# A change to a kernel

A Trainium2 kernel in Tile. Each change is traced through the code before it is run; then its result is given, and at the end why.

## The inputs

From the reference program:

~~~python
D_MODEL = 1024
BATCH = 1
SEQ = 512
DEPTH = 1
GRID_W = 64
CTX_LEN = 256
NORM_EPS = 1e-6
RWKV_WIDTH = 1024
RWKV_HEAD = 64
RWKV_HEADS = RWKV_WIDTH // RWKV_HEAD
DECAY_LORA = 64
AAA_LORA = 64
GATE_LORA = 160
LNX_EPS = 64e-5
LRU_WIDTH = 1024
LRU_BLOCKS = 16
LRU_BLOCK = LRU_WIDTH // LRU_BLOCKS
CONV_W = 4
CONV_LEFT = 2
LRU_C = 8.0
N_EXPERTS = 64
TOP_K = 6
N_GROUPS = 8
TOPK_GROUPS = 4
EXPERT_FF = 256
SHARED_FF = 256
ROUTED_SCALE = 2.5
MOE_BLOCK = 128
OFF_R = 0
OFF_K = OFF_R + RWKV_WIDTH
OFF_V = OFF_K + RWKV_WIDTH
OFF_WD = OFF_V + RWKV_WIDTH
OFF_AD = OFF_WD + 2 * DECAY_LORA
OFF_GD = OFF_AD + 2 * AAA_LORA
RWKV_COLS = OFF_GD + GATE_LORA
OFF_LX = RWKV_COLS
OFF_LG = OFF_LX + LRU_WIDTH
OFF_GATE = OFF_LG + LRU_WIDTH
IN_COLS = OFF_GATE + 2 * D_MODEL
kernel_name = 'hybrid_rwkv7_rglru_moe_flow_block'
~~~

The reference program's inputs, by name, type and shape:

~~~text
x: float32 [1, 512, 1024]
c: float32 [1, 1024]
ctx: float32 [1, 256, 1024]
c_ctx: float32 [1024]
w_mod: float32 [1, 1024, 6144]
b_mod: float32 [1, 6144]
norm_g: float32 [1, 4, 1024]
w_in: float32 [1, 1024, 7584]
shift_mu: float32 [1, 2, 3488]
rw_w0: float32 [1, 2, 1024]
rw_w_up: float32 [1, 2, 64, 1024]
rw_a0: float32 [1, 2, 1024]
rw_a_up: float32 [1, 2, 64, 1024]
rw_g_up: float32 [1, 160, 1024]
rw_k_k: float32 [1, 1024]
rw_k_a: float32 [1, 1024]
rw_r_k: float32 [1, 16, 64]
rw_lnx: float32 [1, 2, 1024]
lru_conv_w: float32 [1, 4, 1024]
lru_conv_b: float32 [1, 1024]
lru_gate_w: float32 [1, 2, 2, 16, 64, 64]
lru_gate_b: float32 [1, 2, 2, 16, 64]
lru_l: float32 [1, 2, 1024]
w_branch_a: float32 [1, 1024, 1024]
w_branch_b: float32 [1, 1024, 1024]
w_out: float32 [1, 1024, 1024]
router_w: float32 [1, 1024, 64]
router_b: float32 [1, 64]
ex_w_gu: float32 [1, 64, 1024, 512]
ex_w_down: float32 [1, 64, 256, 1024]
sh_w_gu: float32 [1, 1024, 512]
sh_w_down: float32 [1, 256, 1024]
~~~

## The kernel

This version passes the check below. Parts that the changes do not touch are left out, as marked.

~~~python
import math
from contextlib import ExitStack
import concourse.bass as bass
import concourse.tile as tile
from concourse import mybir
F32 = mybir.dt.float32
F32R = mybir.dt.float32r
BF = mybir.dt.bfloat16
I32 = mybir.dt.int32
AF = mybir.ActivationFunctionType
ALU = mybir.AluOpType
AX = mybir.AxisListType
PSUM = bass.MemoryType.PSUM
DRAM = bass.MemoryType.DRAM
D = 1024
KC = 8
SEQ = 512
CTX = 256
TOK = SEQ + CTX
OFF_R, OFF_K, OFF_V, OFF_WD, OFF_AD, OFF_GD = 0, 1024, 2048, 3072, 3200, 3328
RWKV_COLS = 3488
NE = 64
TOPK = 6
TOPK_GROUPS = 4
FF = 256
ROUTED_SCALE = 2.5
NSTAT = 2
NBIG = 24
NBUF = 3
OFF_LX = 3488
OFF_LG = 4512
OFF_GATE = 5536
KAPPA = math.exp(-0.5)
EPS = 1e-6
LNX_EPS = 64e-5
LAT = slice(CTX, TOK)
ROWS = {}
_r = 0
for _n, _k in (("c", 8), ("c_ctx", 8), ("b_mod", 48), ("norm_g", 32), ("lru_l", 16), ("k_k", 8), ("k_a", 8),
               ("mu", 56), ("conv_w", 32), ("conv_b", 8), ("gate_b", 32),
               ("w0", 16), ("a0", 16), ("r_k", 8), ("lnx", 16)):
    ROWS[_n] = _r
    _r += _k
def body(tc, A, out, dbg=None, upto=99, lab=lambda s: None):
    nc = tc.nc
    V, S, G, T = nc.vector, nc.scalar, nc.gpsimd, nc.tensor
    dma = nc.sync.dma_start
    es = ExitStack()
    def dump(name, ap):
        if dbg and name in dbg:
            dma(dbg[name], ap)
    cp = es.enter_context(tc.tile_pool(name="consts", bufs=1))
    ps = {}
    def psum_phase(name, **bufs):
        if "es" in ps:
            ps["es"].close()
        if name is None:
            return
        ps["es"] = ExitStack()
        ps["pool"] = ps["es"].enter_context(tc.tile_pool(name=name, bufs=1, space=PSUM))
        ps["bufs"] = bufs
    def pst(tag, shape=(128, 2, 512)):
        return ps["pool"].tile(list(shape), F32, name=f"ps_{tag}", tag=tag, bufs=ps["bufs"][tag])
    psum_phase("psA", z=4)
    drp = es.enter_context(tc.tile_pool(name="drp", bufs=1, space=DRAM))
    lab("const")
    ident = cp.tile([128, 128], F32, name="ident")
    ones = cp.tile([128, 128], F32, name="bones")
    mask = cp.tile([128, 128], F32, name="mask")
    offd = cp.tile([128, 64], F32, name="offd")
    PT = cp.tile([128, 3, 128], F32, name="PT")
    cst = cp.tile([128, 4], F32, name="cst")
# ... lines 73 to 75 left out
    def prm(name, i, n=1, p=128):
        r = ROWS[name] + i
        return PT.rearrange("p a b -> p (a b)")[:p, r:r + n]
    with tc.tile_pool(name="init", bufs=1) as ip:
        jp = ip.tile([128, 128], F32, name="jp")
        G.iota(jp, pattern=[[1, 128]], base=0, channel_multiplier=-1, allow_small_or_imprecise_dtypes=True)
        V.tensor_scalar(ident, jp, 0.0, None, op0=ALU.is_equal)
        jm = ip.tile([128, 128], F32, name="jm")
# ... lines 84 to 91 left out
        cb = ip.tile([128, 64], F32, name="cb")
        G.iota(cb.rearrange("p (a b) -> p a b", b=16), pattern=[[16, 4], [0, 16]], base=0, channel_multiplier=0,
               allow_small_or_imprecise_dtypes=True)
        pm = ip.tile([128, 64], F32, name="pm")
        V.tensor_sub(pm, cb, jm[:, 0:64])
        cl = ip.tile([128, 64], F32, name="cl")
# ... lines 98 to 100 left out
        rows = ip.tile([128, 3, 128], F32, name="rows")
        V.memset(rows[:, 1, :], 0.0)
        V.memset(rows[:, 2, :], 0.0)
        def ld(name, src, n, i=0):
            r = ROWS[name] + i
            nc.scalar.dma_start(rows[r % 128:r % 128 + n, r // 128, :], src)
# ... lines 107 to 130 left out
        cT = ip.tile([128, 8, 32], F32, name="cT")
        V.memset(cT, 0.0)
        th = ip.tile([128, 16], F32, name="cth")
# ... lines 134 to 136 left out
        modT = cp.tile([128, 48, 2], F32, name="modT")
        def mod_round(r):
            pm_ = pst("z")
            for kc in range(KC):
                wm = wmp.tile([128, 2048], F32, name="wm")
# ... lines 142 to 145 left out
            ms = wmp.tile([128, 512], F32, name="ms")
# ... lines 147 to 153 left out
        with tc.tile_pool(name="wmp", bufs=2) as wmp:
# ... lines 155 to 157 left out
    G1 = cp.tile([128, 8, 2], F32, name="G1")
    V.scalar_tensor_tensor(G1, modT[:, 8:16, :], 1.0, prm("norm_g", 0, 8)[:, :, None].to_broadcast([128, 8, 2]),
                           op0=ALU.add, op1=ALU.mult)
    cmu = cp.tile([128, 28], F32, name="cmu")
    V.tensor_add(cmu, prm("mu", 0, 28), prm("mu", 28, 28))
    V.tensor_scalar(cmu, cmu, -1.0, 1.0, op0=ALU.mult, op1=ALU.add)
    lab("xnorm")
    xps = ExitStack()
    xp = xps.enter_context(tc.tile_pool(name="xp", bufs=1))
    xh = xp.tile([128, KC, TOK], F32R, name="xh")
    xl = xp.tile([128, KC, TOK], F32R, name="xl")
    with tc.tile_pool(name="xin", bufs=1) as xi, tc.tile_pool(name="xin2", bufs=2) as xi2:
        xt = xi.tile([128, 6, D], F32, name="xt")
        dma(xt[:, 0:2, :], A["ctx"][0].rearrange("(t p) d -> p t d", p=128))
        dma(xt[:, 2:6, :], A["x"][0].rearrange("(t p) d -> p t d", p=128))
        sq = xi.tile([128, D], F32, name="sq")
        ss = xi.tile([128, 6], F32, name="ss")
        for t in range(6):
            S.activation(sq, xt[:, t, :], AF.Square, accum_out=ss[:, t:t + 1])
        S.activation(ss, ss, AF.Sqrt, scale=1.0 / D, bias=cst[:, 0:1])
        V.reciprocal(ss, ss)
        for t in range(6):
            V.tensor_scalar(xt[:, t, :], xt[:, t, :], ss[:, t:t + 1], None, op0=ALU.mult)
        for kc in range(KC):
            pz = pst("z")
            for t in range(6):
                o = pz[:, 0, 256 + 128 * t:384 + 128 * t] if t < 2 else pz[:, 1, 128 * (t - 2):128 * (t - 1)]
                T.transpose(o, xt[:, t, 128 * kc:128 * kc + 128], ident)
            xm = xi2.tile([128, TOK], F32, name="xm")
            S.activation(xm[:, 0:CTX], pz[:, 0, 256:512], AF.Identity, scale=G1[:, kc, 1:2], bias=modT[:, kc, 1:2])
            S.activation(xm[:, LAT], pz[:, 1, :], AF.Identity, scale=G1[:, kc, 0:1], bias=modT[:, kc, 0:1])
            V.tensor_copy(xh[:, kc, :], xm)
            V.tensor_sub(xl[:, kc, :], xm, xh[:, kc, :])
            if dbg and "xm" in dbg:
                dma(dbg["xm"][:, kc, :], xm)
    wps = ExitStack()
    wp = wps.enter_context(tc.tile_pool(name="wp", bufs=2))
    def load_split(src, n=128):
        for kc in range(KC):
            if kc % 4 == 0:
                raw = wp.tile([128, 4, 128], F32, name="wraw", bufs=3)
                dma(raw[:, :, 0:n], src[512 * (kc // 4):512 * (kc // 4) + 512, :].rearrange("(k p) n -> p k n", p=128))
                wh = wp.tile([128, 4, 128], F32R, name="wh", bufs=3)
                wl = wp.tile([128, 4, 128], F32R, name="wl", bufs=3)
                S.activation(wh[:, :, 0:n], raw[:, :, 0:n], AF.Copy)
                V.tensor_sub(wl[:, :, 0:n], raw[:, :, 0:n], wh[:, :, 0:n])
            yield kc, wh[:, kc % 4, 0:n], wl[:, kc % 4, 0:n]
    def inproj(col, n=128, ctx=True, back="inproj-evac", zl=None, zc=None):
        lab(f'inproj:{col//128}')
        if zl is None:
            z = pst("z")
            zl, zc = z[:, 1, :], z[:, 0, 256:512]
        for kc, wh, wl in load_split(A["w_in"][0, :, col:col + n], n):
            for i, (w, x) in enumerate(((wh, xh), (wh, xl), (wl, xh))):
                st, sp = (kc == 0 and i == 0), (kc == KC - 1 and i == 2)
                T.matmul(zl[:n], w, x[:, kc, LAT], start=st, stop=sp)
                if ctx:
                    T.matmul(zc[:n], w, x[:, kc, 0:CTX], start=st, stop=sp)
        lab(back)
        return zl, zc
    zflat = lambda z: z.rearrange("p a b -> p (a b)")[:, 256:1024]
    yb_d = drp.tile([KC, 128, SEQ], F32, name="yb_d")
    def softplus_neg_l(lp):
        l = prm("lru_l", 0, 16)
        u = lp.tile([128, 16], F32, name="spu")
        nl = lp.tile([128, 16], F32, name="spn")
        V.tensor_scalar(nl, l, -1.0, None, op0=ALU.mult)
        V.tensor_tensor(u, l, nl, op=ALU.min)
        S.activation(u, u, AF.Exp)
        s = lp.tile([128, 16], F32, name="sps")
        V.tensor_scalar(s, u, 2.0, None, op0=ALU.add)
        V.reciprocal(s, s)
        V.tensor_mul(s, s, u)
        s2 = lp.tile([128, 16], F32, name="sps2")
        V.tensor_mul(s2, s, s)
        p = lp.tile([128, 16], F32, name="spp")
        V.tensor_scalar(p, s2, 1.0 / 17, 1.0 / 15, op0=ALU.mult, op1=ALU.add)
        for k in (13, 11, 9, 7, 5, 3, 1):
            V.tensor_mul(p, p, s2)
            V.tensor_scalar(p, p, 1.0 / k, None, op0=ALU.add)
        V.tensor_mul(p, p, s)
        V.tensor_scalar(nl, nl, 0.0, None, op0=ALU.max)
        sp = cp.tile([128, 16], F32, name="sp")
        V.scalar_tensor_tensor(sp, p, 2.0, nl, op0=ALU.mult, op1=ALU.add)
        return sp
    def seqview(t, d):
        c, l = t[:, 0:CTX], t[:, LAT]
        if d:
            c, l = c[:, ::-1], l[:, ::-1]
        return c, l.rearrange("p (c r) -> p r c", r=8)
    def lru():
        with tc.tile_pool(name="lru1", bufs=1) as l1, tc.tile_pool(name="lru2", bufs=1) as l2:
            sp = softplus_neg_l(l1)
            sp2 = l1.tile([128, 16], F32, name="sp2")
            V.tensor_scalar(sp2, sp, 2.0, None, op0=ALU.mult)
            spm4 = l1.tile([128, 16], F32, name="spm4")
            V.tensor_scalar(spm4, sp, -4.0, None, op0=ALU.mult)
            gb2 = l1.tile([128, 32], F32, name="gb2")
            V.tensor_scalar(gb2, prm("gate_b", 0, 32), 0.5, None, op0=ALU.mult)
            zx = l1.tile([128, 259 + 704], F32, name="zx")
# ... lines 258 to 260 left out
            for j in range(KC):
                gw = l2.tile([128, 4, 64], F32, name="gw", bufs=2)
# ... lines 263 to 267 left out
                xc = l2.tile([128, TOK], F32, name="xc")
# ... lines 269 to 278 left out
                for d in range(2):
                    tg = []
                    for g in range(2):
# ... lines 282 to 287 left out
                        t = l2.tile([128, TOK], F32, name=f"tg{g}")
# ... lines 289 to 292 left out
                    a0 = l2.tile([128, TOK], F32, name="a0")
                    S.activation(a0, t0, AF.Exp, scale=spm4[:, k:k + 1], bias=spm4[:, k:k + 1])
                    S.activation(t0, t0, AF.Tanh, scale=sp2[:, k:k + 1], bias=sp2[:, k:k + 1])
                    sq = l2.tile([128, TOK], F32, name="lsq")
# ... lines 297 to 300 left out
                    aq = l2.tile([128, TOK], F32, name="aq")
                    bq = l2.tile([128, TOK], F32, name="bq")
# ... lines 303 to 307 left out
                    hq = l2.tile([128, TOK], F32, name=f"hq{d}")
                    V.tensor_tensor_scan(hq, aq, bq, 0.0, op0=ALU.mult, op1=ALU.add)
                    hs.append(seqview(hq, d)[1])
                hsum = l2.tile([128, SEQ], F32, name="hsum")
# ... lines 312 to 315 left out
                q = l2.tile([128, SEQ], F32, name="gq")
# ... lines 317 to 321 left out
                yb = l2.tile([128, SEQ], F32, name="yb", bufs=2)
                V.scalar_tensor_tensor(yb, q, 0.5, hsum, op0=ALU.mult, op1=ALU.mult)
                dma(yb_d[j], yb)
                if dbg and "yb" in dbg:
                    dma(dbg["yb"][j], yb)
    ya_d = drp.tile([KC, 128, SEQ], F32, name="ya_d")
    def rwkv():
        psum_phase('psR', zl=2, zc=1, a=1, m=1, c=1, y=1)
        rs = ExitStack()
        r1 = rs.enter_context(tc.tile_pool(name="rw1", bufs=1))
        r2 = rs.enter_context(tc.tile_pool(name="rw2", bufs=2))
        dr2 = rs.enter_context(tc.tile_pool(name="rwd", bufs=2, space=DRAM))
        wdT = r1.tile([128, TOK], F32, name="wdT")
        adT = r1.tile([128, TOK], F32, name="adT")
        gdT = r1.tile([128, 2, SEQ], F32, name="gdT")
        rmask = r1.tile([128, 8, 64], BF, name="rmask")
        V.memset(rmask, 1.0)
        V.memset(rmask[:, :, 0:1], 0.0)
        hw0 = r1.tile([128, 32], F32, name="hw0")
        V.tensor_scalar(hw0, prm("w0", 0, 32), 0.5, None, op0=ALU.mult)
        hka = r1.tile([128, 8, 2], F32, name="hka")
        V.tensor_scalar(hka[:, :, 0], prm("k_a", 0, 8), 0.5, None, op0=ALU.mult)
        V.tensor_scalar(hka[:, :, 1], prm("k_a", 0, 8), -0.5, 1.0, op0=ALU.mult, op1=ALU.add)
        zp = r1.tile([128, 12, 66], F32, name="zp")
# ... lines 346 to 348 left out
        E = r1.tile([128, 8, 65], F32, name="E")
        V.memset(E[:, :, 0:1], 1.0)
        QL = r1.tile([64, 2, 16, 16], F32, name="QL")
        V.memset(QL[:, 1], 0.0)
        V.memset(QL[:, 1].rearrange("p a b -> p (a b)")[:, 0:256:17], 1.0)
        DD = r1.tile([128, 8, 2, 64], F32, name="DD")
        V.memset(DD, 0.0)
        def shifted(col, ti, dest, n=128, ctx=True):
            zl = pst("zl", (128, 512))
            zc = pst("zc", (128, 256)) if ctx else None
            inproj(col, n, ctx, zl=zl, zc=zc)
            zl = zl[:n]
            c0 = 0 if ctx else 4
            t3 = lambda ap: ap.rearrange("p (c t) -> p c t", t=64)
            S.activation(zp[:n, 4:12, 1:65], t3(zl), AF.Copy)
# ... lines 364 to 381 left out
        def rev(ap, d):
            return ap[:, ::-1] if d else ap
        def span(d, g):
            a = 256 * g if (g == 0 or d == 0) else 256 * (3 - g)
            return slice(a, a + 256)
        c3 = lambda ap: ap.rearrange("p (c t) -> p c t", t=64)
        def pair_vr(j, P):
            lab(f'pair_in:{j}')
            lw = r2.tile([128, 3, 128], F32, name="lw")
            lg = r2.tile([32, 128], F32, name="lg")
            cs = slice(128 * j, 128 * j + 128)
            dma(lw[:, 0, :], A["rw_w_up"][0].rearrange("d r c -> (d r) c")[:, cs])
            dma(lw[:, 1, :], A["rw_a_up"][0].rearrange("d r c -> (d r) c")[:, cs])
            dma(lw[:, 2, :], A["rw_g_up"][0, 0:128, cs])
            dma(lg, A["rw_g_up"][0, 128:160, cs])
            P["lw"], P["lg"] = lw, lg
            v = P["v"] = r2.tile([128, TOK], F32, name="zv")
            shifted(OFF_V + 128 * j, 16 + j, v)
            r = P["r"] = r2.tile([128, SEQ], F32, name="zr")
            shifted(OFF_R + 128 * j, j, r, ctx=False)
        def pair_k(j, P):
            k = P["k"] = r2.tile([128, TOK], F32, name="zk", bufs=1)
            shifted(OFF_K + 128 * j, 8 + j, k)
            lab(f'kk:{j}')
            kk = P["kk"] = r2.tile([128, TOK], F32, name="kk", bufs=1)
            sq = r1.tile([128, TOK], F32, name="ksq", tag="tmp")
            S.activation(sq, k, AF.Square, scale=prm("k_k", j))
            S.activation(kk, k, AF.Copy, scale=prm("k_k", j))
            z = pst("a")
            for t in range(6):
                T.matmul(z[:, 0, 2 * t:2 * t + 2], sq[:, 128 * t:128 * t + 128], ones[:, 0:128:64], start=True, stop=True)
            rn = r1.tile([128, 6, 2], F32, name="rn")
            V.tensor_scalar(rn, z[:, 0, 0:12].rearrange("p (a b) -> p a b", b=2), 1e-24, None, op0=ALU.max)
            S.activation(rn, rn, AF.Sqrt)
            V.reciprocal(rn, rn)
            for t in range(6):
                o = z[:, 0, 256 + 128 * t:384 + 128 * t] if t < 2 else z[:, 1, 128 * (t - 2):128 * (t - 1)]
                for h in range(2):
                    T.matmul(o[64 * h:64 * h + 64], rn[:, t, h:h + 1].to_broadcast([128, 64]), ident, start=True, stop=True,
                             tile_position=(0, 64 * h))
            V.tensor_tensor(kk, kk, zflat(z), op=ALU.mult)
            P["kds"] = r1.tile([128, SEQ], F32, name="kds")
            P["y"] = r1.tile([128, SEQ], F32, name="y")
        def prep(j, g, P):
            lab(f'lora+elem:{j}.{g}')
            Gd = {}
            z = pst("a")
            for w, x in ((0, wdT), (1, adT)):
                for d in range(2):
                    q = slice(64 * d, 64 * d + 64)
                    T.matmul(z[:, d, 256 * w:256 * w + 256], P["lw"][q, w, :], x[q, span(d, g)], start=True, stop=True,
                             tile_position=(64 * d, 0))
            cum = r1.tile([128, 2, 256], F32, name="cum")
            tha = r1.tile([128, 2, 256], F32, name="tha")
            for w, o in ((0, cum), (1, tha)):
                for d in range(2):
                    S.activation(rev(o[:, d, :], d), z[:, d, 256 * w:256 * w + 256], AF.Tanh, scale=0.5,
                                 bias=hw0[:, 16 * w + 8 * d + j:][:, 0:1])
            cf = cum.rearrange("p d t -> p (d t)")
            V.tensor_scalar(cf, cf, 1.0, None, op0=ALU.add)
            V.tensor_tensor_scan(cf, rmask.rearrange("p c t -> p (c t)"), cf, 0.0, op0=ALU.mult, op1=ALU.add)
            S.activation(E[:, :, 1:65], c3(cf), AF.Exp, scale=-KAPPA / 2)
            S.activation(cf, cf, AF.Exp, scale=KAPPA / 2)
            Ei = cum
            Pc = Gd["P"] = r2.tile([128, 2, 4], F32, name="Pc", bufs=3)
            V.tensor_copy(Pc, E[:, :, 64].rearrange("p (d c) -> p d c", d=2))
            aE = r1.tile([128, 2, 256], F32, name="aE")
            V.scalar_tensor_tensor(aE, tha, 1.0, Ei, op0=ALU.add, op1=ALU.mult)
            V.tensor_scalar(tha, tha, hka[:, j, 0:1], hka[:, j, 1:2], op0=ALU.mult, op1=ALU.add)
            AR = Gd["AR"] = r2.tile([128, 2, 4, 128], F32, name="AR", bufs=3)
            BK = r2.tile([128, 2, 4, 3, 64], F32, name="BK", bufs=1)
            for d in range(2):
                sl = span(d, g)
                kk, k = c3(rev(P["kk"][:, sl], d)), c3(rev(P["k"][:, sl], d))
                V.tensor_tensor(AR[:, d, :, 0:64], kk, E[:, 4 * d:4 * d + 4, 0:64], op=ALU.mult)
                V.scalar_tensor_tensor(BK[:, d, :, 1, :], kk, -0.5, c3(aE[:, d, :]), op0=ALU.mult, op1=ALU.mult)
                kd = tha[:, d, :]
                V.tensor_tensor(c3(kd), k, c3(kd), op=ALU.mult)
                V.tensor_tensor(BK[0:64, d, :, 0, :], c3(kd[0:64]), c3(Ei[0:64, d, :]), op=ALU.mult)
                V.tensor_tensor(BK[64:128, d, :, 2, :], c3(kd[64:128]), c3(Ei[64:128, d, :]), op=ALU.mult)
                if g:
                    ls = slice(sl.start - 256, sl.stop - 256)
                    V.tensor_tensor(AR[:, d, :, 64:128], c3(rev(P["r"][:, ls], d)), E[:, 4 * d:4 * d + 4, 1:65], op=ALU.mult)
                    o = rev(P["kds"][:, ls], d)
                    if g == 1:
                        G.tensor_scalar(o, kd, 1.0, None, op0=ALU.mult)
                    else:
                        G.tensor_tensor(o, o, kd, op=ALU.add)
            lab(f'A-stage:{j}.{g}')
            W = 128 if g else 64
            AM = Gd["AM"] = r2.tile([128, 2, 4, 2, W], F32, name="AM", bufs=3)
# ... lines 473 to 485 left out
            BKt = Gd["BKt"] = r2.tile([128, 2, 2, 4, 64], F32, name="BKt", bufs=3)
            UV = Gd["UV"] = r2.tile([128, 2, 4, 2, 64], F32, name="UV", bufs=3)
# ... lines 488 to 494 left out
            vb = r1.tile([128, 256], F32, name="vb")
            G.tensor_scalar(vb, P["v"][:, span(1, g)][:, ::-1], 1.0, None, op0=ALU.mult)
            pt = pst("a", (128, 2, 4, 64))
            for d in range(2):
                vs = vb if d else P["v"][:, span(0, g)]
                for i in range(4):
                    for h in range(2):
# ... lines 502 to 507 left out
            Ao = Gd["Ao"] = r2.tile([128, 4, 2, 64], F32, name="Ao")
            Dg = dr2.tile([2, 4, 4, 2, 16, 16], F32, name="Dg")
# ... lines 510 to 514 left out
                    dma(Dg[h, b].rearrange("i d s t -> s i d t"), AM[q, h, :, :, 16 * b:16 * b + 16])
            L = r1.tile([64, 16, 16], F32, name="L")
            dma(L, Dg.rearrange("h b i d s t -> (h b i d) s t"))
            lab(f'subst:{j}.{g}')
            Q1 = QL[:, 1]
            tmp = r1.tile([64, 15 * 15], F32, name="ltmp")
            for s in range(14, -1, -1):
                n = 15 - s
                tv = tmp[:, 0:n * n].rearrange("p (a b) -> p a b", b=n)
                V.tensor_tensor(tv, L[:, s, None, s + 1:16].to_broadcast([64, n, n]), Q1[:, s + 1:16, s + 1:16], op=ALU.mult)
                V.tensor_reduce(Q1[:, s + 1:16, s:s + 1], tv, axis=AX.X, op=ALU.add)
            G.tensor_scalar(QL[:, 0], Q1.rearrange("p c s -> p s c"), 1.0, None, op0=ALU.mult)
            Gd["Qg"] = Qg = dr2.tile([2, 4, 8, 2, 16, 16], F32, name="Qg")
            dma(Qg.rearrange("h b m x s c -> (h b m) (x s c)"), QL.rearrange("p x s c -> p (x s c)"))
            return Gd
        def merge16(j, g, Gd):
            lab(f'merge16:{j}.{g}')
            Ao, Qg = Gd["Ao"], Gd["Qg"]
            for h in range(2):
                for b in range(4):
                    q = slice(64 - 64 * h + 16 * b, 64 - 64 * h + 16 * b + 16)
                    dma(DD.rearrange("p m x c -> p (m x) c")[q, :, 16 * b:16 * b + 16],
                        Qg[h, b].rearrange("m x s c -> s (m x) c"))
            NT = r1.tile([128, 8, 64], F32, name="NT")
            Qf = Gd["Q"] = r2.tile([128, 8, 64], F32, name="Qf")
            def mm(lhs, rhs):
                pm = pst("m", (128, 8, 64))
                for m in range(8):
                    for h in range(2):
                        q = slice(64 * h, 64 * h + 64)
                        T.matmul(pm[q, m, :], lhs(q, m), rhs(q, m), start=True, stop=True, tile_position=(64 * h, 64 * h))
                return pm
            S.activation(NT, mm(lambda q, m: Ao[q, m // 2, m % 2, :], lambda q, m: DD[q, m, 1, :]), AF.Copy)
            for it in range(3):
                pm = mm(lambda q, m: NT[q, m, :], (lambda q, m: Qf[q, m, :]) if it else (lambda q, m: DD[q, m, 0, :]))
                V.tensor_tensor(Qf, pm, DD[:, :, 0, :], op=ALU.add)
        def chain(j, g, P, Gd, H):
            lab(f'chain:{j}.{g}')
            AR, AM, BKt, UV, Q, Pc = (Gd[k] for k in ("AR", "AM", "BKt", "UV", "Q", "P"))
            py = pst("y", (128, 2, 4, 64)) if g else None
            for i in range(4):
                ch = pst("c", (128, 8, 64))
                first = H is None
                X = r2.tile([128, 2, 64], F32, name="X")
                for d in range(2):
                    for h in range(2):
                        q, p = slice(64 * h, 64 * h + 64), slice(64 - 64 * h, 128 - 64 * h)
                        if not first:
                            T.matmul(ch[p, d, :], AR[q, d, i, 0:64], H[q, d, :], start=True, stop=False,
                                     tile_position=(64 * h, 64 - 64 * h))
                        T.matmul(ch[p, d, :], AM[q, h, i, d, 0:64], UV[q, d, i, h, :], start=first, stop=True,
                                 tile_position=(64 * h, 64 - 64 * h))
                V.tensor_copy(X, ch[:, 0:2, :])
                for d in range(2):
                    for h in range(2):
                        p = slice(64 - 64 * h, 128 - 64 * h)
                        T.matmul(ch[p, 2 + d, :], Q[p, 2 * i + d, :], X[p, d, :], start=True, stop=True,
                                 tile_position=(64 - 64 * h, 64 - 64 * h))
                V.tensor_copy(UV[64:128, :, i, 0, :], ch[64:128, 2:4, :])
                S.activation(UV[0:64, :, i, 1, :], ch[0:64, 2:4, :], AF.Copy)
                for d in range(2):
                    for h in range(2):
                        q = slice(64 * h, 64 * h + 64)
                        T.matmul(ch[q, 4 + d, :], BKt[:, h, d, i, :], UV[:, d, i, h, :], start=True, stop=True,
                                 tile_position=(0, 64 * h))
                Hn = r2.tile([128, 2, 64], F32, name="H")
                if not first:
                    HP = r2.tile([128, 2, 64], F32, name="HP")
                    G.tensor_tensor(HP, H, Pc[:, :, i:i + 1].to_broadcast([128, 2, 64]), op=ALU.mult)
                for d in range(2):
                    if first:
                        S.activation(Hn[:, d, :], ch[:, 4 + d, :], AF.Copy, scale=Pc[:, d, i:i + 1])
                    else:
                        V.scalar_tensor_tensor(Hn[:, d, :], ch[:, 4 + d, :], Pc[:, d, i:i + 1], HP[:, d, :],
                                               op0=ALU.mult, op1=ALU.add)
                if g:
                    for d in range(2):
                        for h in range(2):
                            q = slice(64 * h, 64 * h + 64)
                            T.matmul(py[q, d, i, :], H[q, d, :], AR[q, d, i, 64:128], start=True, stop=False,
                                     tile_position=(64 * h, 64 * h))
                            T.matmul(py[q, d, i, :], UV[:, d, i, h, :], AM[:, h, i, d, 64:128], start=False, stop=True,
                                     tile_position=(0, 64 * h))
                H = Hn
            if g:
                for d in range(2):
                    sl = span(d, g)
                    o = rev(P["y"][:, sl.start - 256:sl.stop - 256], d)
                    src = py[:, d].rearrange("p i t -> p (i t)")
                    if g == 1:
                        S.activation(o, src, AF.Copy)
                    else:
                        V.tensor_tensor(o, o, src, op=ALU.add)
            return H
        def post(j, P):
            lab(f'post:{j}')
            y = P["y"]
            if j == 1:
                dump("y1", y)
            z = pst("a")
            T.matmul(z[:, 0, :], ones, y, start=True, stop=True)
            V.scalar_tensor_tensor(y, z[:, 0, :], -1.0 / 64, y, op0=ALU.mult, op1=ALU.add)
            sq = r1.tile([128, SEQ], F32, name="ysq", tag="tmp")
            S.activation(sq, y, AF.Square)
            for t in range(4):
                T.matmul(z[:, 1, 2 * t:2 * t + 2], sq[:, 128 * t:128 * t + 128], ones[:, 0:128:64], start=True, stop=True)
            rs_ = r1.tile([128, 4, 2], F32, name="yrs")
            S.activation(rs_, z[:, 1, 0:8].rearrange("p (a b) -> p a b", b=2), AF.Sqrt, scale=1.0 / 64, bias=cst[:, 1:2])
            V.reciprocal(rs_, rs_)
            for t in range(4):
                for h in range(2):
                    T.matmul(z[64 * h:64 * h + 64, 0, 128 * t:128 * t + 128], rs_[:, t, h:h + 1].to_broadcast([128, 64]), ident,
                             start=True, stop=True, tile_position=(0, 64 * h))
            V.tensor_tensor(y, y, z[:, 0, :], op=ALU.mult)
            S.activation(y, y, AF.Identity, scale=prm("lnx", j), bias=prm("lnx", 8 + j))
            q = P["kds"]
            V.scalar_tensor_tensor(q, P["r"], prm("r_k", j), q, op0=ALU.mult, op1=ALU.mult)
            z2 = pst("a")
            T.matmul(z2[:, 0, :], ones, q, start=True, stop=True)
            T.matmul(z2[:, 1, :], P["lw"][:, 2, :], gdT[:, 0, :], start=True, stop=False)
            T.matmul(z2[:, 1, :], P["lg"], gdT[:32, 1, :], start=False, stop=True)
            V.tensor_tensor(q, P["v"][:, LAT], z2[:, 0, :], op=ALU.mult)
            G.tensor_tensor(y, y, q, op=ALU.add)
            ya = y
            V.tensor_tensor(ya, y, z2[:, 1, :], op=ALU.mult)
            dma(ya_d[j], ya)
            if dbg and "ya" in dbg:
                dma(dbg["ya"][j], ya)
        NG = 3 * KC
        Ps = [{} for _ in range(KC)]
        Gs = {}
        def s1(n):
            if n < NG:
                j, g = divmod(n, 3)
                if g == 0:
                    pair_k(j, Ps[j])
                Gs[n] = prep(j, g, Ps[j])
        pair_vr(0, Ps[0])
        s1(0)
        s1(1)
        merge16(0, 0, Gs[0])
        pair_vr(1, Ps[1])
        H = None
        for n in range(NG):
            j, g = divmod(n, 3)
            H = chain(j, g, Ps[j], Gs[n], H if g else None)
            if n + 1 < NG:
                merge16(*divmod(n + 1, 3), Gs[n + 1])
            if g == 2:
                post(j, Ps[j])
                if j + 2 < KC:
                    pair_vr(j + 2, Ps[j + 2])
            s1(n + 2)
            del Gs[n]
        rs.close()
    u_d = drp.tile([SEQ, D], F32, name="u_d")
    y_d = drp.tile([SEQ * TOPK, D], F32, name="y_d")
    def split(dst_h, dst_l, src):
        S.activation(dst_h, src, AF.Copy)
        V.tensor_sub(dst_l, src, dst_h)
    def bcast_row(dst, cols, pz):
        for k in range(KC):
            T.matmul(pz[:, k // 4, 128 * (k % 4):128 * (k % 4) + 128], cols[:, k:k + 1].to_broadcast([128, 128]), ident,
                     start=True, stop=True)
        S.activation(dst, pz.rearrange("p a b -> p (a b)"), AF.Copy)
    def merge(mh, ml):
        lab('merge')
        with tc.tile_pool(name="mo2", bufs=2) as p2, tc.tile_pool(name="mo3", bufs=1) as p3:
            yh = [p3.tile([128, KC, SEQ], F32R, name=f"yh{b}") for b in range(2)]
            yl = [p3.tile([128, KC, SEQ], F32R, name=f"yl{b}") for b in range(2)]
            for b, src in ((1, yb_d), (0, ya_d)):
                for k in range(KC):
                    raw = p2.tile([128, SEQ], F32, name="yraw")
                    dma(raw, src[k])
                    split(yh[b][:, k, :], yl[b][:, k, :], raw)
            for j in range(KC):
                gt = []
                for b in range(2):
                    z, _ = inproj(OFF_GATE + 1024 * b + 128 * j, ctx=False, back='merge')
                    t = p2.tile([128, SEQ], F32, name=f"gt{b}")
                    S.activation(t, z, AF.Tanh, scale=0.5)
                    gt.append(t)
                z = pst("z")
                for b, nm in ((0, "w_branch_a"), (1, "w_branch_b")):
                    for kc, wh, wl in load_split(A[nm][0, :, 128 * j:128 * j + 128]):
                        for i, (w, x) in enumerate(((wh, yh[b]), (wh, yl[b]), (wl, yh[b]))):
                            T.matmul(z[:, b, :], w, x[:, kc, :], start=(kc == 0 and i == 0), stop=(kc == KC - 1 and i == 2))
                for b in range(2):
                    V.scalar_tensor_tensor(gt[b], gt[b], 1.0, z[:, b, :], op0=ALU.add, op1=ALU.mult)
                V.tensor_tensor(gt[0], gt[0], gt[1], op=ALU.add)
                split(mh[:, j, :], ml[:, j, :], gt[0])
    def project(p1, p2, mh, ml, yo):
        lab('outproj')
        for hf in range(2):
            hs = slice(512 * hf, 512 * hf + 512)
            woh = p1.tile([128, KC, 512], F32R, name="woh")
            wol = p1.tile([128, KC, 512], F32R, name="wol")
            for kc in range(KC):
                raw = p2.tile([128, 512], F32, name="woraw")
                dma(raw, A["w_out"][0, 128 * kc:128 * kc + 128, hs])
                split(woh[:, kc, :], wol[:, kc, :], raw)
            for t in range(4):
                ts = slice(128 * t, 128 * t + 128)
                z = pst("z")
                for kc in range(KC):
                    for i, (a, b) in enumerate(((mh, woh), (mh, wol), (ml, woh))):
                        T.matmul(z[:, 0, :], a[:, kc, ts], b[:, kc, :], start=(kc == 0 and i == 0),
                                 stop=(kc == KC - 1 and i == 2))
                S.activation(yo[:, t, hs], z[:, 0, :], AF.Copy, scale=0.5)
    def post_norm(p1, p2, yo, h_sb, u_sb, gp2):
        lab('postnorm')
        cols = p1.tile([128, 3, 8], F32, name="cols")
# ... lines 727 to 729 left out
        gp1 = p1.tile([128, D], F32, name="gp1")
        g2 = p1.tile([128, D], F32, name="g2")
        s2 = p1.tile([128, D], F32, name="s2")
# ... lines 733 to 735 left out
        ss = p1.tile([128, 2, 4], F32, name="mss")
        sq = p1.tile([128, D], F32, name="msq")
# ... lines 738 to 741 left out
        for t in range(4):
            xr = p2.tile([128, D], F32, name="xr")
# ... lines 744 to 753 left out
    def load_expert(wgu, wdn, gu_src, dn_src):
        dma(wgu, gu_src.rearrange("(p k) n -> p k n", k=KC))
        dma(wdn, dn_src.rearrange("(p k) n -> p k n", k=2))
    def swiglu_pre(gu, tmpp, gate):
        th = tmpp.tile([128, FF], F32, name="th")
        S.activation(th, gu[:, 0:FF], AF.Tanh, scale=0.5)
        V.scalar_tensor_tensor(th, th, 1.0, gu[:, 0:FF], op0=ALU.add, op1=ALU.mult)
        h = tmpp.tile([128, FF], F32, name="hh")
        V.scalar_tensor_tensor(h, th, 0.5 if gate is None else gate, gu[:, FF:], op0=ALU.mult, op1=ALU.mult)
        return h
    def down(ps, tp, h, parts, dst):
        pt = ps.tile([128, 2, 128], F32, name="pht", tag="hT")
        for k in range(2):
            T.transpose(pt[:, k, :], h[:, k:FF:2], ident)
        hT = tp.tile([128, 2, 128], F32, name="hT")
        S.activation(hT, pt, AF.Copy)
        py = ps.tile([128, 2, 512], F32, name="pyo", tag="y")
# ... lines 771 to 777 left out
    def split3(dst, src, tp):
        r = tp.tile([128, 4, NE], F32, name="sp3")
        V.tensor_copy(dst[:, :, :, 0], src)
        V.tensor_sub(r, src, dst[:, :, :, 0])
        V.tensor_copy(dst[:, :, :, 1], r)
        V.tensor_sub(r, r, dst[:, :, :, 1])
        V.tensor_copy(dst[:, :, :, 2], r)
    def moe(u_sb, sh):
        ms = ExitStack()
        c1 = ms.enter_context(tc.tile_pool(name="mc", bufs=1))
        ep = ms.enter_context(tc.tile_pool(name="ep", bufs=NBUF))
        t2 = ms.enter_context(tc.tile_pool(name="mt2", bufs=2))
        m1 = ms.enter_context(tc.tile_pool(name="mps", bufs=1, space=PSUM))
        PosP = c1.tile([128, 4, NE], F32, name="PosP")
        RT = c1.tile([128, 4, NE, 7], BF, name="RT")
        er_i = c1.tile([1, NE], I32, name="er_i")
        ov_i = c1.tile([1, NE], I32, name="ov_i")
        nov_i = c1.tile([1, 1], I32, name="nov_i")
        sl_f = c1.tile([128, 128], F32, name="sl_f")
        G.iota(sl_f, pattern=[[1, 128]], base=1, channel_multiplier=0, allow_small_or_imprecise_dtypes=True)
        io64 = c1.tile([128, NE], F32, name="io64")
        G.iota(io64, pattern=[[1, NE]], base=0, channel_multiplier=0, allow_small_or_imprecise_dtypes=True)
        ov_d = drp.tile([NE, 2], F32, name="ov_d")
        ugs = []
        for b in range(2):
            ug = c1.tile([128, D], F32, name=f"ug{b}")
# ... lines 804 to 806 left out
        def fetch_static(r):
            wts[r] = ep.tile([128, KC, 2 * FF], F32, name="wgu"), ep.tile([128, 2, D], F32, name="wdn")
            load_expert(*wts[r], A["ex_w_gu"][0, r], A["ex_w_down"][0, r])
        def fetch(r, ap):
            e = nc.sync.value_load(ap, min_val=0, max_val=NE - 1)
            wts[r] = ep.tile([128, KC, 2 * FF], F32, name="wgu"), ep.tile([128, 2, D], F32, name="wdn")
            load_expert(*wts[r], A["ex_w_gu"][0, bass.ds(e, 1)].rearrange("o k n -> (o k) n"),
                        A["ex_w_down"][0, bass.ds(e, 1)].rearrange("o k n -> (o k) n"))
        lab('router')
        with tc.tile_pool(name="rt", bufs=1) as rp:
            uT = rp.tile([128, KC, SEQ], F32, name="uT")
            for k in range(KC):
                pz = m1.tile([128, 2, 512], F32, name="ptr", tag="tr")
# ... lines 820 to 822 left out
            rw = rp.tile([128, KC, NE], F32, name="rw")
            dma(rw, A["router_w"][0].rearrange("(k p) n -> p k n", p=128))
            rb = rp.tile([128, NE], F32, name="rb")
            dma(rb, A["router_b"][0:1, :].to_broadcast([128, NE]))
            shg = ep.tile([128, KC, 2 * FF], F32, name="shg", tag="wgu")
            dma(shg, A["sh_w_gu"][0].rearrange("(k p) n -> p k n", p=128))
            shd = ep.tile([128, 2, D], F32, name="shd", tag="wdn")
# ... lines 830 to 832 left out
            pl = m1.tile([128, 4, NE], F32, name="pl", tag="gu", bufs=2)
# ... lines 834 to 836 left out
            sc = rp.tile([128, 4, NE], F32, name="sc")
            S.activation(sc, pl, AF.Tanh, scale=0.5)
            V.tensor_scalar(sc, sc, 0.5, 0.5, op0=ALU.mult, op1=ALU.add)
            bi = rp.tile([128, 4, 8, 8], F32, name="bi")
            bif = bi.rearrange("p t a b -> p t (a b)")
            V.tensor_tensor(bif, sc, rb[:, None, :].to_broadcast([128, 4, NE]), op=ALU.add)
            m8 = rp.tile([128, 4, 8, 8], F32, name="m8", tag="x2")
# ... lines 844 to 846 left out
            gs = rp.tile([128, 4, 8], F32, name="gs")
            V.tensor_tensor(gs, m8[:, :, :, 0], m8[:, :, :, 1], op=ALU.add)
            tri8 = rp.tile([128, 8, 8], F32, name="tri8")
            G.iota(tri8, pattern=[[-1, 8], [1, 8]], base=0, channel_multiplier=0, allow_small_or_imprecise_dtypes=True)
            V.tensor_scalar(tri8, tri8, 0.0, None, op0=ALU.is_lt)
            c1_ = rp.tile([128, 4, 8, 8], F32, name="c1_", tag="x3")
            c2_ = rp.tile([128, 4, 8, 8], F32, name="c2_", tag="x1")
# ... lines 854 to 859 left out
            gr = rp.tile([128, 4, 8, 1], F32, name="gr")
            V.tensor_reduce(gr, c1_, axis=AX.X, op=ALU.add)
            V.tensor_scalar(gr, gr, float(TOPK_GROUPS), None, op0=ALU.is_lt)
            mk = rp.tile([128, 4, 8, 8], F32, name="mk")
            V.tensor_tensor(mk, bi, gr.to_broadcast([128, 4, 8, 8]), op=ALU.mult)
            pen = rp.tile([128, 4, 8, 1], F32, name="pen")
# ... lines 866 to 868 left out
            t8 = rp.tile([128, 4, 8], F32, name="t8")
# ... lines 870 to 872 left out
            sel = rp.tile([128, 4, NE], F32, name="sel")
            eq = rp.tile([128, 4, NE], F32, name="eq", tag="x4")
            V.tensor_tensor(sel, mkf, v6, op=ALU.is_gt)
            V.tensor_tensor(eq, mkf, v6, op=ALU.is_equal)
            ng = rp.tile([128, 4, 1], F32, name="ng")
            V.tensor_reduce(ng, sel, axis=AX.X, op=ALU.add)
            V.tensor_scalar(ng, ng, -1.0, float(TOPK), op0=ALU.mult, op1=ALU.add)
            one64 = rp.tile([128, NE], F32, name="one64")
            V.memset(one64, 1.0)
            ce = rp.tile([128, 4, NE], F32, name="ce", tag="x1")
# ... lines 883 to 887 left out
            MX = rp.tile([128, 3, 4, NE], F32, name="MX")
# ... lines 889 to 895 left out
            selb = rp.tile([128, 4, NE], BF, name="selb")
            V.tensor_copy(selb, sel)
            lt = rp.tile([128, 128], F32, name="lt")
            G.iota(lt, pattern=[[1, 128]], base=0, channel_multiplier=-1, allow_small_or_imprecise_dtypes=True)
            ltb = rp.tile([128, 128], BF, name="ltb")
            V.tensor_scalar(ltb, lt, 0.0, None, op0=ALU.is_ge)
            onb = rp.tile([128, 128], BF, name="onb")
            V.memset(onb, 1.0)
            pp = m1.tile([128, 4, NE], F32, name="pp", tag="gu", bufs=2)
            for t in range(4):
                for t_ in range(t + 1):
                    T.matmul(pp[:, t, :], ltb if t_ == t else onb, selb[:, t_, :], start=t_ == 0, stop=t_ == t)
            V.tensor_tensor(MX[:, 0], pp, sel, op=ALU.mult)
            pc = m1.tile([128, 2, NE], F32, name="pc", tag="hT")
            for t in range(4):
                T.matmul(pc[:, 0, :], onb, selb[:, t, :], start=t == 0, stop=t == 3)
            crow = rp.tile([128, NE], F32, name="crow")
# ... lines 913 to 915 left out
            ccol = rp.tile([NE, 1], F32, name="ccol")
            V.tensor_copy(ccol, pc[:NE, 1, 0:1])
            bigr = rp.tile([128, NE], F32, name="bigr")
            V.tensor_scalar(bigr, io64, -1.0, float(NE - 1), op0=ALU.mult, op1=ALU.add)
            krow = rp.tile([128, NE], F32, name="krow")
            V.scalar_tensor_tensor(krow, crow, float(NE), bigr, op0=ALU.mult, op1=ALU.add)
            V.tensor_scalar(krow[:, 0:NSTAT], bigr[:, 0:NSTAT], 1e6, None, op0=ALU.add)
            io_c = rp.tile([128, 1], F32, name="io_c")
            G.iota(io_c, pattern=[[0, 1]], base=0, channel_multiplier=1, allow_small_or_imprecise_dtypes=True)
            eyek = rp.tile([NE, NE], F32, name="eyek")
            kcol = rp.tile([NE, 1], F32, name="kcol")
            V.tensor_tensor(eyek, krow[:NE], ident[:NE, :NE], op=ALU.mult)
            V.tensor_reduce(kcol, eyek, axis=AX.X, op=ALU.add)
            gt_ = rp.tile([NE, NE], F32, name="gt_")
            V.tensor_scalar(gt_, krow[:NE], kcol, None, op0=ALU.is_gt)
            rank = rp.tile([NE, 1], F32, name="rank")
            V.tensor_reduce(rank, gt_, axis=AX.X, op=ALU.add)
            Pm = rp.tile([NE, NE], F32, name="Pm")
# ... lines 934 to 936 left out
            cs = rp.tile([128, 2, NE], F32, name="cs")
            V.tensor_copy(cs, pc)
            V.tensor_copy(er_i, cs[0:1, 1, :])
            for m in range(3):
                po = m1.tile([128, 4, NE], F32, name="po", tag="gu", bufs=2)
                pq = m1.tile([128, 4, 128], F32, name="pq", tag="tr")
                for t in range(4):
                    T.transpose(pq[:NE, t, :], MX[:, m, t, :], ident)
                mt = rp.tile([NE, 4, 128], F32, name="mt", tag="x4")
# ... lines 946 to 952 left out
                else:
                    gf = rp.tile([128, 4, NE], F32, name="gf", tag="x2")
# ... lines 955 to 960 left out
            x = rp.tile([NE, NE], F32, name="ox")
            capr = rp.tile([NE, NE], F32, name="capr")
# ... lines 963 to 965 left out
            nb = rp.tile([NE, NE], F32, name="nb")
# ... lines 967 to 969 left out
            ce_ = rp.tile([NE, NE], F32, name="ce_")
            V.tensor_tensor_scan(ce_, one64[:NE], nb, 0.0, op0=ALU.mult, op1=ALU.add)
            V.tensor_scalar(nov_i, ce_[0:1, NE - 1:NE], 1.0, None, op0=ALU.max)
            le = rp.tile([NE, NE], F32, name="le")
            V.tensor_scalar(le, ce_, io_c[:NE], None, op0=ALU.is_le)
            ov = rp.tile([NE, 4], F32, name="ov")
# ... lines 976 to 986 left out
            pe_ = m1.tile([1, NE], F32, name="pe_", tag="hT")
# ... lines 988 to 991 left out
            for t in range(4):
                gu = m1.tile([128, 2 * FF], F32, name="gu", tag="gu", bufs=2)
# ... lines 994 to 999 left out
        def slots_of(groups):
            lab('slots')
            oh = t2.tile([128, 4, 128], BF, name="oh")
            p7 = m1.tile([128, 8], F32, name="p7", tag="p7")
            for q, pos, base, val in groups:
                n = q.stop - q.start
                for t in range(4):
                    if base is None:
                        V.tensor_scalar(oh[:, t, q], sl_f[:, 0:n], pos(t), None, op0=ALU.is_equal)
                    else:
                        V.tensor_scalar(oh[:, t, q], sl_f[:, 0:n], base, pos(t), op0=ALU.add, op1=ALU.is_equal)
                for t in range(4):
                    T.matmul(p7[q, 0:7], oh[:, t, q], val(t), start=t == 0, stop=t == 3,
                             tile_position=(0, q.start))
            s7 = t2.tile([128, 12], F32, name="s7")
            V.tensor_copy(s7[:, 0:7], p7[:, 0:7])
            ix = t2.tile([128, 2], I32, name="ix")
# ... lines 1017 to 1023 left out
            ix0 = t2.tile([128, 1], I32, name="ix0")
            V.tensor_copy(ix0, ix[:, 0:1])
            G.indirect_dma_start(out=ug, out_offset=None, in_=u_d[:, :],
                                 in_offset=bass.IndirectOffsetOnAxis(ap=ix0[:, 0:1], axis=0),
                                 bounds_check=SEQ - 1, oob_is_err=False)
            ix1 = t2.tile([128, 1], I32, name="ix1", bufs=3)
            V.tensor_copy(ix1, ix[:, 1:2])
            return ug, ix1, s7[:, 10:11]
        def rank_cols(r, q):
            return q, (lambda t: PosP[:, t, r:r + 1]), None, (lambda t: RT[:, t, r, :])
        def run_unit(slot, parts):
            lab('unit')
            ug, ix1, gate = slot
            pt = m1.tile([128, KC, 128], F32, name="pt", tag="tr")
            for k in range(KC):
                T.transpose(pt[:, k, :], ug[:, k:D:KC], ident)
            uT = t2.tile([128, KC, 128], F32, name="uTe")
            S.activation(uT[:, 0:4, :], pt[:, 0:4, :], AF.Copy)
            V.tensor_copy(uT[:, 4:8, :], pt[:, 4:8, :])
            gu = m1.tile([128, 2 * FF], F32, name="gu", tag="gu", bufs=2)
# ... lines 1044 to 1047 left out
            ys = t2.tile([128, D], F32, name="ys")
            down(m1, t2, h, [(q, wd) for q, wg, wd in parts], ys)
            G.indirect_dma_start(out=y_d[:, :], out_offset=bass.IndirectOffsetOnAxis(ap=ix1[:, 0:1], axis=0),
                                 in_=ys, in_offset=None, bounds_check=SEQ * TOPK - 1, oob_is_err=False)
        full = slice(0, 128)
        units = [[r] for r in range(NBIG)] + [[r, r + 1] for r in range(NBIG, NE, 2)]
        def qs(unit):
            return [full] if len(unit) == 1 else [slice(0, 64), slice(64, 128)]
        order = [r for u_ in units for r in u_]
        nxt = [NSTAT]
        def prefetch(upto_):
            while nxt[0] < min(upto_, NE):
                r = nxt[0]
                fetch(r, er_i[0:1, r:r + 1])
                nxt[0] += 1
        msp = ms.enter_context(tc.manual_schedule(engines={mybir.EngineType.SP}))
        prefetch(NBUF)
        slot = slots_of([rank_cols(r, q) for r, q in zip(units[0], qs(units[0]))])
# ... lines 1066 to 1072 left out
        def overflow(i_ap, e_ap):
            fetch(NE, e_ap)
            rbt = t2.tile([128, 2], F32, name="rbt")
            dma(rbt, i_ap.to_broadcast([128, 2]))
            oh = t2.tile([128, NE], F32, name="ovoh")
            V.tensor_scalar(oh, io64, rbt[:, 0:1], None, op0=ALU.is_equal)
            ohb = oh[:, None, :].to_broadcast([128, 4, NE])
            pr = t2.tile([128, 4, NE], F32, name="ovpr")
            pos = t2.tile([128, 4, 1], F32, name="ovpos")
            V.tensor_tensor(pr, PosP, ohb, op=ALU.mult)
            V.tensor_reduce(pos, pr, axis=AX.X, op=ALU.add)
            val = t2.tile([128, 4, 7], BF, name="ovval")
            vf = t2.tile([128, 4, 7, 1], F32, name="ovvf")
# ... lines 1086 to 1092 left out
        nv = nc.values_load(nov_i[0:1, 0:1], min_val=1, max_val=NE)
        with tc.For_i(1, nv, 1) as i:
            overflow(ov_d[bass.ds(i, 1), :], ov_i[0:1, bass.ds(i, 1)])
        ms.close()
    def final(h_sb, sh, gp2):
        lab('final')
        with tc.tile_pool(name="fin", bufs=2) as fp:
            for t in range(4):
                Y = fp.tile([128, TOPK, D], F32, name="Y")
                dma(Y, y_d[128 * TOPK * t:128 * TOPK * (t + 1), :].rearrange("(p k) d -> p k d", k=TOPK))
                acc = fp.tile([128, D], F32, name="acc")
# ... lines 1104 to 1107 left out
                sq = fp.tile([128, D], F32, name="fsq")
                ss = fp.tile([128, 1], F32, name="fss")
# ... lines 1110 to 1114 left out
                dma(out[0, 128 * t:128 * t + 128, :], acc)
    if upto >= 1 and upto != 2:
        lru()
    if upto >= 2:
        rwkv()
    if upto >= 3:
        rmh = tc.tile_pool(name="mh", bufs=1, side="right")
        rm = rmh.__enter__()
        mh = rm.tile([128, KC, SEQ], F32R, name="mh")
        ml = rm.tile([128, KC, SEQ], F32R, name="ml")
# ... lines 1125 to 1128 left out
        hp = es.enter_context(tc.tile_pool(name="hp", bufs=1))
        h_sb = hp.tile([128, 4, D], F32, name="h_sb")
        gp2 = hp.tile([128, D], F32, name="gp2")
        sh = hp.tile([128, 4, D], F32, name="sh")
        with tc.tile_pool(name="up", bufs=1) as up:
            u_sb = up.tile([128, 4, D], F32, name="u_sb")
            with tc.tile_pool(name="pj1", bufs=1) as p1, tc.tile_pool(name="pj2", bufs=2) as p2:
                yo = p1.tile([128, 4, D], F32, name="yo")
# ... lines 1137 to 1147 left out
_INS = ["x", "c", "ctx", "c_ctx", "w_mod", "b_mod", "norm_g", "w_in", "shift_mu", "rw_w0", "rw_w_up", "rw_a0", "rw_a_up",
        "rw_g_up", "rw_k_k", "rw_k_a", "rw_r_k", "rw_lnx", "lru_conv_w", "lru_conv_b", "lru_gate_w", "lru_gate_b", "lru_l",
        "w_branch_a", "w_branch_b", "w_out", "router_w", "router_b", "ex_w_gu", "ex_w_down", "sh_w_gu", "sh_w_down"]
def kernel(**inputs):
# ... lines 1152 to 1156 left out
    for name in _INS:
        a = np.ascontiguousarray(inputs[name])
        arrays[f"in_{name}"] = a
        aps[name] = nc.dram_tensor(f"in_{name}", a.shape, mybir.dt.from_np(a.dtype), kind="ExternalInput").ap()
    out = nc.dram_tensor("out_0", (1, SEQ, D), F32, kind="ExternalOutput").ap()
    with tile.TileContext(nc) as tc:
        body(tc, aps, out)
    r = run_bass_kernel_spmd(nc, [arrays], core_ids=[0])
    return r.results[0]["out_0"]
~~~

## The check

Each version is built for the chip and then run in the instruction-level simulator with its race detector on. The run must end, and the outputs must be finite and agree with the reference within bounds. A version can fail by a data race, a semaphore race, a deadlock, NaN or inf, wrong values, a read of memory that it has not written, or a refusal by the build. The simulator fills memory that was never written with NaN and refuses most reads of bytes that still belong to an earlier tile. Tile gives a tile its slot at its first write; tiles of one tag take their slots in the order in which the code first writes them, while other ready work may be reordered; a deadlock over slots is found when the kernel is built.

## Change 1, to the kernel above

~~~diff
--- before.py
+++ after.py
@@ -27,6 +27,7 @@
 NSTAT = 2
 NBIG = 24
 NBUF = 3
+HP_CHAIN = 10000
 OFF_LX = 3488
 OFF_LG = 4512
 OFF_GATE = 5536
@@ -657,15 +658,17 @@
         H = None
         for n in range(NG):
             j, g = divmod(n, 3)
-            H = chain(j, g, Ps[j], Gs[n], H if g else None)
+            s1(n + 2)
             if n + 1 < NG:
                 merge16(*divmod(n + 1, 3), Gs[n + 1])
-            if g == 2:
-                post(j, Ps[j])
-                if j + 2 < KC:
-                    pair_vr(j + 2, Ps[j + 2])
-            s1(n + 2)
+            with tc.high_priority(offset=HP_CHAIN):
+                H = chain(j, g, Ps[j], Gs[n], H if g else None)
+            if n % 3 == 0 and n:
+                post(j - 1, Ps[j - 1])
+                if j + 1 < KC:
+                    pair_vr(j + 1, Ps[j + 1])
             del Gs[n]
+        post(KC - 1, Ps[KC - 1])
         rs.close()
     u_d = drp.tile([SEQ, D], F32, name="u_d")
     y_d = drp.tile([SEQ * TOPK, D], F32, name="y_d")
~~~

### Trace

1. The diff, hunk by hunk.
 - `HP_CHAIN = 10000`: a Python constant, with no buffer.
 - `s1(n + 2)` moves from the end of trip n to its start, ahead of `merge16(n+1)`, `chain(n)` and any `post`. It touches `zk`, `kk`, `kds`, `y`, `tha`, `cum`, `AR`, `BK`, `AM`, `BKt`, `UV`, `Ao`, `Dg`, `Qg` and PSUM tag `a`.
 - `merge16(n+1)` moves ahead of `chain(n)`. It touches `Qf`, `NT`, `DD` and PSUM tag `m`.
 - `chain` goes inside `tc.high_priority(offset=HP_CHAIN)`. It touches tags `c`, `y`, `X`, `H`, `HP`.
 - `post(j)` moves from g == 2 to trip 3(j+1), after that trip's chain. `pair_vr(j+2)` moves with it and is now written `pair_vr(j + 1)`. They touch `kds`, `y`, `tmp`, `lw`, `lg`, `zv`, `zr`, tag `a`.
 - `post(KC - 1, ...)` is added after the loop.

2. Code order by hand.
 - Prologue: pair_vr(0), pair_k(0), prep(0,0), prep(0,1), merge16(0,0), pair_vr(1).
 - n=0: prep(0,2), merge16(0,1), chain(0,0).
 - n=1: pair_k(1), prep(1,0), merge16(0,2), chain(0,1).
 - n=2: prep(1,1), merge16(1,0), chain(0,2).
 - n=3: prep(1,2), merge16(1,1), chain(1,0), post(0), pair_vr(2).
 - n=12: prep(4,2), merge16(4,1), chain(4,0), post(3), pair_vr(5).
 - n=21: prep(7,2), merge16(7,1), chain(7,0), post(6); `j + 1 < KC` is 8 < 8, so no pair_vr.
 - n=22, 23: `if n < NG` stops s1(24) and s1(25); after the loop comes post(7).
 Every pair gets exactly one post, and each `Ps` entry is filled before use: pair_vr(2) comes in trip 3 and prep(2,0) in trip 4.

3. Do the three-deep tiles still fit? `AR`, `AM`, `BKt`, `UV`, `Pc` have bufs=3. Trip 0 writes the third set. Trip 1 writes set 3 into the slot of set 0, whose last reader is chain(0), written in trip 0. In trip 12, set 14 replaces set 11, read by chain(11) in trip 11. The last, set 23 in trip 21, replaces set 20, read in trip 20. No wait points forward in the code, so these close.

4. Two-deep tiles. `Qf` of n+1 is written before chain(n), and takes the slot of n-1, which chain(n-1) has finished reading. `Ao` of n+2 takes the slot of n, whose reader merge16(n) is in trip n-1. `Dg` is consumed inside its own prep by the `L` load. `zv`, `zr`, `lw`, `lg` of pair 2 are written after post(0), the last reader of pair 0's. These hold as well.

5. Single tiles of a pair: `zk` and `kk` of pair 1 are written in trip 1, after prep(0,2) in trip 0 has read pair 0's. Does `y` of pair 1 come too early? Its first write is in chain(1,1), trip 4, after post(0) in trip 3. The tile() call in pair_k(1) takes no slot. `y` closes on that order.

6. `kds` is `r1.tile([128, SEQ], F32, name="kds")`, one slot. Pair 0's is written in prep(0,1) and prep(0,2) and read in post(0): `V.scalar_tensor_tensor(q, P["r"], ..., q, ...)`, the matmul `ones, q`, and `G.tensor_tensor(y, y, q, op=ALU.add)`. Pair 1's first write is `G.tensor_scalar(o, kd, 1.0, None, op0=ALU.mult)` under `if g == 1`, in prep(1,1), trip 2. That precedes post(0), trip 3. In the old order post(0) came in trip 2 before s1(4), so the release stood ahead of the write. Now the write must wait for work that the code places later.

7. Is that wait fatal, or may ready work of post(0) overtake? Post(0) has no data dependency on prep(1,1), and other ready work may be reordered. So a cycle must be shown through tags whose order is fixed. Post(0) starts with `z = pst("a")` and `T.matmul(z[:, 0, :], ones, y, ...)`. Tag `a` has one buffer (`a=1` in `psum_phase`). Before it in the code, prep(1,2) of trip 3 first writes its own `z = pst("a")` with the lora matmuls. Post(0)'s tile therefore takes the slot only after prep(1,2)'s has been released.

8. What releases prep(1,2)'s `z`? Its readers include `S.activation(rev(o[:, d, :], d), z[...], AF.Tanh, ...)` with o = `tha`. `tha` is `r1.tile([128, 2, 256], F32, name="tha")`, one slot. The previous holder is prep(1,1)'s `tha`, and `kd = tha[:, d, :]` is the source of the blocked `G.tensor_scalar(o, kd, ...)`. That `tha` cannot be released until the write to pair 1's `kds` has run.

9. The ring is then complete:
 - the write to `kds` of pair 1 waits for post(0)'s readers of `kds` of pair 0;
 - post(0)'s use of `q` needs nothing from `y` for its first line, but its reader `T.matmul(z2[:, 0, :], ones, q)` sits on `z2 = pst("a")`, after `z` in tag order;
 - both `a` tiles wait for prep(1,2)'s `z` to be released;
 - that waits for prep(1,2)'s `tha`;
 - that waits for prep(1,1)'s `tha`, held by the write to `kds` of pair 1.
 No timing enters, only slot counts of one and first-write order.

10. Could `high_priority` open the ring? It encloses only chain, which touches neither `kds`, `tha` nor tag `a`. It ranks ready work and frees no slot. Could prep's omitted lines open it? They are partly left out, but the printed reads of `tha` and `z` and the printed post lines already bind all links; more accesses can only add holders.

11. Remaining places. The last trips and post(7) have no successor for `kds`. `tmp` is shared by `ksq` and `ysq`: pair_k(1) writes it in trip 1 and post(0) in trip 3, in code order with short lifetimes. Engines and operands are the same instructions as before, with no new memory or dtype. Chain(1,0) passes `None` for H as g is 0.

12. Weighing: the slot ring among `kds`, `a` and `tha` is certain on every schedule and is met first for pairs 0 and 1, while Tile assigns slots, before any value is computed. No data race or wrong value was found beside it. The forecast is a deadlock, found when the kernel is built.

Verdict before the run: it deadlocks (chance of passing: 4 in 100).

### Result

The version deadlocked.

~~~text
DeadlockException: Deadlock detected!
Tile lw_4420 (needed by I-4422, InstDMACopy from kernel.py::394) is waiting for a slot of tag 'lw' (without tag= or offset=, a tile's tag is its name) of pool 'rw2' (bufs=2); all of that tag's slots are held by lw_2201, lw_2789.
Tile lg_4421 (needed by I-4425, InstDMACopy from kernel.py::397) is waiting for a slot of tag 'lg' (without tag= or offset=, a tile's tag is its name) of pool 'rw2' (bufs=2); all of that tag's slots are held by lg_2202, lg_2790.
Tile zv_4426 (needed by I-4490, InstActivation from kernel.py::365) is waiting for a slot of tag 'zv' (without tag= or offset=, a tile's tag is its name) of pool 'rw2' (bufs=2); all of that tag's slots are held by zv_2207, zv_2795.
Tile ps_zl_4540 (needed by I-4548, InstMatmult from kernel.py::214) is waiting for a slot of tag 'zl' of pool 'psR' (bufs=2); all of that tag's slots are held by ps_zl_4427, ps_zl_4498.
Tile ps_zc_4541 (needed by I-4549, InstMatmult from kernel.py::216) is waiting for a slot of tag 'zc' of pool 'psR' (bufs=1); all of that tag's slots are held by ps_zc_4428.
Tile wh_5766 (needed by I-5768, InstActivation from kernel.py::203) is waiting for a slot of tag 'wh' (without tag= or offset=, a tile's tag is its name) of pool 'wp' (bufs=3); all of that tag's slots are held by wh_4544, wh_4574, wh_5736.
Tile wraw_5847 (needed by I-5848, InstDMACopy from kernel.py::200) is waiting for a slot of tag 'wraw' (without tag= or offset=, a tile's tag is its name) of pool 'wp' (bufs=3); all of that tag's slots are held by wraw_5764, wraw_5804, wraw_5822.
Tile kds_3333 (needed by I-3724, InstTensorScalarPtr from kernel.py::468) is waiting for a slot of tag 'kds' (without tag= or offset=, a tile's tag is its name) of pool 'rw1' (bufs=1); all of that tag's slots are held by kds_2419.
[cut]
~~~

## Trying a fix

Step 6 found it: kds_3333, needed by I-3724 at line 468, waits for the one slot that kds_2419 holds. The waits for lw, lg and zv fit the pair_vr behind post; the message is cut. Pair overlap needs two kds slots, with 2048 bytes given back elsewhere.

~~~diff
--- before.py
+++ after.py
@@ -197,5 +197,5 @@
         for kc in range(KC):
             if kc % 4 == 0:
-                raw = wp.tile([128, 4, 128], F32, name="wraw", bufs=3)
+                raw = wp.tile([128, 4, 128], F32, name="wraw", bufs=2)
                 dma(raw[:, :, 0:n], src[512 * (kc // 4):512 * (kc // 4) + 512, :].rearrange("(k p) n -> p k n", p=128))
                 wh = wp.tile([128, 4, 128], F32R, name="wh", bufs=3)
@@ -422,5 +422,5 @@
                              tile_position=(0, 64 * h))
             V.tensor_tensor(kk, kk, zflat(z), op=ALU.mult)
-            P["kds"] = r1.tile([128, SEQ], F32, name="kds")
+            P["kds"] = r1.tile([128, SEQ], F32, name="kds", bufs=2)
             P["y"] = r1.tile([128, SEQ], F32, name="y")
         def prep(j, g, P):
~~~

Pair 2 first writes kds in trip 5, after post(0) in trip 3, so two slots close in code order. The printed tiles come near 208 KiB per partition; the added 2048 bytes are balanced by one wraw slot fewer. Each wraw is read by its activation and tensor_sub before the next load, so two slots cannot ring. Hidden risks are left-out tiles and another ring that the kds one masked. Chance of passing: 86 in 100.

The patched version passed the check.

The pass confirms that a second `kds` slot removes the deadlock and the check found no second fault behind it; the patched version was not run on a chip. It cures the fault and keeps the reordered loop whole. It gives up one of three `wraw` slots, and so some load-ahead. The `kds` hunk was not run without the `wraw` hunk: the need for the latter rests on a space sum.

## Why change 1 failed

The rule that decides the case is given with the check: tiles of one tag are first written in code order, each taking its slot at that write. With one slot, the last reader of the earlier tile must be able to run before the next tile's first write. Before the change, `post(j, Ps[j])` at g == 2 stood ahead of `s1(n + 2)` in the same trip, so `kds` was released first.

On a chip. The build stops while the instructions are being ordered, so no program exists and nothing reaches a chip.

The trace in hindsight. Steps 6 to 9 decided it, and they hold. The result bears out step 6, and of step 10 that raising the priority of `chain` did not open the ring. The links of steps 7 and 8 through `a` and `tha` are not in the printed part of the message and rest on printed code. Step 10 allows for omitted lines of `prep` but does not depend on them. The waits on `lw`, `lg` and `zv` fit step 4, which placed pair 2's loads after `post(0)`. The patched version passed with `a` and `tha` still at one slot each, so widening `kds` was enough to open the ring.

To carry over. When a software pipeline moves a stage's last reader later, check for each tag whether the first write that needs the slot again now precedes that reader in code order, and whether the reader in turn waits, through a data dependency or another tag whose slots are all held, for that write.
